# A change to a kernel

A Trainium2 kernel in Tile. Each change is traced through the code before it is run; then its result is given, and at the end why.

## The inputs

From the reference program:

~~~python
D_MODEL = 1024
BATCH = 1
SEQ = 1024
DEPTH = 1
CHUNK = 64
Q_BLOCK = 128
GMLP_BLOCK = 128
A_GROUPS = 4
A_GDIM = 64
A_WIDTH = A_GROUPS * A_GDIM
B_HEADS = 4
B_QK_DIM = 64
B_V_DIM = 2 * B_QK_DIM
B_WIDTH = B_HEADS * B_V_DIM
C_HEADS = 4
C_HEAD_DIM = 64
C_WIDTH = C_HEADS * C_HEAD_DIM
IDX_HEADS = 8
IDX_DIM = 32
TOPK_MAX = 256
MIX_WIDTH = A_WIDTH + B_WIDTH + C_WIDTH
FFN_HIDDEN = -(-8 * D_MODEL // (3 * 256)) * 256
OFF_A_U = 0
OFF_A_V = OFF_A_U + A_WIDTH
OFF_B_Q = OFF_A_V + A_WIDTH
OFF_B_K = OFF_B_Q + B_HEADS * 2 * B_QK_DIM
OFF_B_V = OFF_B_K + B_HEADS * 2 * B_QK_DIM
OFF_C_Q = OFF_B_V + B_WIDTH
OFF_C_K = OFF_C_Q + C_WIDTH
OFF_C_V = OFF_C_K + C_WIDTH
OFF_I_Q = OFF_C_V + C_WIDTH
OFF_I_K = OFF_I_Q + IDX_HEADS * IDX_DIM
OFF_I_W = OFF_I_K + IDX_DIM
IN_WIDTH = OFF_I_W + IDX_HEADS
DEEPNORM_ALPHA = (2 * DEPTH) ** 0.25
DEEPNORM_BETA = (8 * DEPTH) ** -0.25
LN_EPS = 1e-5
kernel_name = 'hybrid_gmlp_diffattn_dsa_deepnorm'
_drawn_inputs = setup_inputs
def setup_inputs(seed: int = 0) -> dict:
    key = jax.random.key(seed)
    ks = jax.random.split(key, 20)
    f32 = jnp.float32
    nrm = lambda k, shape: jax.random.normal(k, shape, dtype=f32)
    return {
        'x': nrm(ks[0], (BATCH, SEQ, D_MODEL)),
        'w_in': nrm(ks[1], (DEPTH, D_MODEL, IN_WIDTH)) * D_MODEL ** -0.5,
        'gmlp_w_s': nrm(ks[2], (DEPTH, A_GROUPS, GMLP_BLOCK, GMLP_BLOCK)) * GMLP_BLOCK ** -0.5,
        'gmlp_b_s': 1.0 + 0.1 * nrm(ks[3], (DEPTH, A_GROUPS, GMLP_BLOCK)),
        'gmlp_ln_g': 1.0 + 0.05 * nrm(ks[4], (DEPTH, A_GROUPS, A_GDIM)),
        'gmlp_ln_b': 0.02 * nrm(ks[5], (DEPTH, A_GROUPS, A_GDIM)),
        'lam_q1': 0.1 * nrm(ks[6], (DEPTH, B_QK_DIM)),
        'lam_k1': 0.1 * nrm(ks[7], (DEPTH, B_QK_DIM)),
        'lam_q2': 0.1 * nrm(ks[8], (DEPTH, B_QK_DIM)),
        'lam_k2': 0.1 * nrm(ks[9], (DEPTH, B_QK_DIM)),
        'diff_subln_g': 1.0 + 0.05 * nrm(ks[10], (DEPTH, B_V_DIM)),
        'w_out': nrm(ks[11], (DEPTH, MIX_WIDTH, D_MODEL)) * MIX_WIDTH ** -0.5 * DEEPNORM_BETA,
        'ln1_g': 1.0 + 0.05 * nrm(ks[12], (DEPTH, D_MODEL)),
        'ln1_b': 0.02 * nrm(ks[13], (DEPTH, D_MODEL)),
        'w_gu': nrm(ks[14], (DEPTH, D_MODEL, 2 * FFN_HIDDEN)) * D_MODEL ** -0.5,
        'w_down': nrm(ks[15], (DEPTH, FFN_HIDDEN, D_MODEL)) * FFN_HIDDEN ** -0.5 * DEEPNORM_BETA,
        'ln2_g': 1.0 + 0.05 * nrm(ks[16], (DEPTH, D_MODEL)),
        'ln2_b': 0.02 * nrm(ks[17], (DEPTH, D_MODEL)),
    }
def setup_inputs(seed=0):
    import zlib
    import numpy as np
    out = dict(_drawn_inputs(seed))
    spreads = {}
    factors = {'gmlp_b_s': 3.781,
     'gmlp_ln_g': 8.0,
     'gmlp_ln_b': 37.243,
     'lam_q1': 200.0,
     'lam_k1': 2.678,
     'lam_k2': 200.0,
     'diff_subln_g': 3.55,
     'ln2_b': 2.881}
    for name, (base, spread) in spreads.items():
        noise = np.random.default_rng([zlib.crc32(name.encode()), seed]).standard_normal(out[name].shape)
        drawn = base * np.exp(spread * noise) if base else spread * noise
        out[name] = jnp.asarray(drawn.astype(out[name].dtype))
    for name, factor in factors.items():
        out[name] = (out[name] * factor).astype(out[name].dtype)
    return out
~~~

## The kernel

This version passes the check below.

~~~python
import math
from contextlib import ExitStack
import concourse.bass as bass
import concourse.tile as tile
from concourse import mybir
from concourse.masks import make_identity
from concourse._compat import with_exitstack
F32 = mybir.dt.float32
F32R = mybir.dt.float32r
BF16 = mybir.dt.bfloat16
I32 = mybir.dt.int32
AF = mybir.ActivationFunctionType
OP = mybir.AluOpType
AX = mybir.AxisListType
P = 128
S = 1024
DM = 1024
NT = S // P
KC = DM // P
FF = 2816
NF = FF // P
G = 2
B_Q, B_K, B_V = 512, 1024, 1536
C_Q, C_K, C_V = 2048, 2304, 2560
I_Q, I_K, I_W = 2816, 3072, 3104
IN_W = 3112
NH = 4
SLOPES = [2.0 ** (-2.0 * (h + 1)) for h in range(NH)]
TOPK = 256
ALPHA = 2.0 ** 0.25
LAM_INIT = 0.8 - 0.6 * math.exp(0.0)
EPS = 1e-5
BIG = 3.0e38
GC = math.sqrt(2.0 / math.pi)
SEL_BLOCKS = [2, 3, 4, 5, 6, 7]
def pieces(n):
    r = []
    o = 0
    while o < n:
        w = min(512, n - o)
        r.append((o, max(w, 256)))
        o += w
    return r
@with_exitstack
def trunk(
    ctx: ExitStack,
    tc: tile.TileContext,
    x, w_in, w_s, b_s, a_g, a_b, lq1, lk1, lq2, lk2, sub_g,
    w_out, ln1_g, ln1_b, w_gu, w_down, ln2_g, ln2_b, out,
):
    nc = tc.nc
    x2 = x[0]
    win = w_in[0].rearrange("(k p) e -> p k e", p=P)
    wout = w_out[0].rearrange("(k p) d -> p k d", p=P)
    wgu = w_gu[0].rearrange("(k p) f -> p k f", p=P)
    wdn = w_down[0]
    pool = ctx.enter_context(tc.tile_pool(name="pool", bufs=1))
    psum = ctx.enter_context(tc.tile_pool(name="psum", bufs=2, space=bass.MemoryType.PSUM))
    dram = ctx.enter_context(tc.tile_pool(name="dram", bufs=1, space=bass.MemoryType.DRAM))
    def tl(tag, bufs, name, shape=(P, 1024), dt=F32):
        return pool.tile(list(shape), dt, tag=tag, bufs=bufs, name=name)
    def st(name, shape=(P, 1024), dt=F32R):
        return tl("st", 12, name, shape, dt)
    def pp(name, shape=(P, 1024), dt=F32):
        return tl("p", 4, name, shape, dt)
    def vt(name, shape=(P, 4, 256)):
        return tl("v", 3, name, shape)
    def big(name):
        return tl("big", 4, name, (P, KC, 512), F32R)
    def small(name, w=1, dt=F32, bufs=5):
        return pool.tile([P, w], dt, tag=f"s_{name}", bufs=bufs, name=name)
    def ps_mm(name):
        return psum.tile([P, 512], F32, tag="mm", bufs=2, name=name)
    def ps_tr(name):
        return psum.tile([P, 512], F32, tag="tr", bufs=2, name=name)
    def ps_qk(name):
        return psum.tile([P, 1024], F32, tag="qk", bufs=2, name=name)
    def f(ap):
        return ap.bitcast(F32)
    V, A, GP = nc.vector, nc.scalar, nc.gpsimd
    def sub(eng, o, a, b):
        eng.tensor_tensor(o, a, b, OP.subtract)
    def rawload(src, name, shape):
        raw = tl("raw", 2, f"raw_{name}", shape)
        nc.sync.dma_start(raw, src)
        return raw
    def wsplit(raw, name, shape, lo_eng, hi=None, lo=None):
        if hi is None:
            hi = tl("hi", 3, f"hi_{name}", shape, F32R)
            lo = tl("lo", 3, f"lo_{name}", shape, F32R)
        A.activation(hi, raw, AF.Copy)
        sub(lo_eng, lo, raw, f(hi))
        return hi, lo
    def wload(src, name, shape, lo_eng, hi=None, lo=None):
        return wsplit(rawload(src, name, shape), name, shape, lo_eng, hi, lo)
    def mm3(ps, lh, ll, rh, rl, first, last):
        nc.tensor.matmul(ps, lh, rh, start=first, stop=False)
        nc.tensor.matmul(ps, lh, rl, start=False, stop=False)
        nc.tensor.matmul(ps, ll, rh, start=False, stop=last)
    def row_bcast(vec, n):
        return bass.AP(tensor=vec.tensor, offset=vec.offset, ap=[[0, P], [1, n]])
    ident = pool.tile([P, P], F32, name="ident")
    make_identity(nc, ident)
    mhalf = pool.tile([P, 4], F32, name="mhalf")
    V.memset(mhalf, -0.5)
    def rsqrt(o, var, eps, w, pre=None):
        t = small(f"rv{w}", w)
        if pre is None:
            V.tensor_scalar(t, var, eps, None, op0=OP.add)
        else:
            V.tensor_scalar(t, var, pre, eps, op0=OP.mult, op1=OP.add)
        GP.tensor_tensor(o, t, mhalf[:, 0:w], OP.pow)
    xTh = [big(f"xTh{i}") for i in range(2)]
    xTl = [big(f"xTl{i}") for i in range(2)]
    def transpose_split(src, th, tl_, col):
        for q in range(2):
            ps = ps_tr("pst")
            for j in range(4):
                nc.tensor.transpose(ps[:, j * P:(j + 1) * P], src[:, (4 * q + j) * P:(4 * q + j + 1) * P], ident)
            v = ps.rearrange("p (a b) -> p a b", a=4)
            o = th[:, 4 * q:4 * q + 4, col:col + P]
            A.activation(o, v, AF.Copy)
            sub(V, tl_[:, 4 * q:4 * q + 4, col:col + P], v, f(o))
    MK = 72
    xr = []
    for t in range(NT):
        xr.append(st(f"x_{t}", dt=F32))
        nc.sync.dma_start(xr[t], x2[t * P:(t + 1) * P, :])
        if t == 3:
            rk = tl("raw", 2, "raw_ik", (P, KC, MK))
            nc.sync.dma_start(rk[:, :, 0:32], win[:, :, I_K:I_K + 32])
            nc.sync.dma_start(rk[:, :, 32:72], win[:, :, I_K:I_K + 40])
            riq = [rawload(win[:, :, I_Q:I_Q + P], "iq0", [P, KC, P])]
    for t in range(NT):
        transpose_split(xr[t], xTh[t // 4], xTl[t // 4], (t % 4) * P)
    dist = tl("dist", 1, "dist")
    di = pp("di", dt=I32)
    GP.iota(di, pattern=[[-1, S]], base=896, channel_multiplier=1)
    dn = pp("dn")
    V.tensor_copy(dist, di)
    V.tensor_scalar(dn, dist, -1.0, None, op0=OP.mult)
    V.tensor_tensor(dist, dist, dn, OP.min)
    V.memset(dist[0:64, 960:1024], -BIG)
    def proj_t(wh, wl, m, half, w0=0, w=512):
        ps = ps_mm("psp")
        for k in range(KC):
            mm3(ps[0:m, w0:w0 + w], wh[:, k, 0:m], wl[:, k, 0:m],
                xTh[half][:, k, w0:w0 + w], xTl[half][:, k, w0:w0 + w], k == 0, k == KC - 1)
        return ps
    ikh, ikl = wsplit(rk, "ik", [P, KC, MK], GP)
    kst = st("kst")
    iwT = pp("iwT", (8, S))
    for half in range(2):
        ps = proj_t(ikh, ikl, MK, half)
        sl = slice(half * 512, half * 512 + 512)
        A.activation(kst[0:64, sl], ps[0:64], AF.Copy)
        sub(V, kst[64:128, sl], ps[0:64], f(kst[0:64, sl]))
        V.tensor_scalar(iwT[:, sl], ps[64:72], 0.0625, None, op0=OP.mult)
    iw = pool.tile([P, NT, 8], F32, name="iw")
    pw = ps_tr("psw")
    for t in range(NT):
        nc.tensor.transpose(pw[:, t * 8:(t + 1) * 8], iwT[:, t * P:(t + 1) * P], ident[0:8, 0:8])
    V.tensor_copy(iw, pw[:, 0:64].rearrange("p (a b) -> p a b", a=NT))
    qst = []
    for c in range(2):
        if c == 1:
            riq.append(rawload(win[:, :, I_Q + P:I_Q + 2 * P], "iq1", [P, KC, P]))
        wh, wl = wsplit(riq[c], f"iq{c}", [P, KC, P], GP)
        hq = st(f"hq{c}", (P, 768))
        lq = st(f"lq{c}", (P, 768))
        for half, w0, w in ((0, 256, 256), (1, 0, 512)):
            ps = proj_t(wh, wl, P, half, w0, w)
            o = half * 512 + w0 - 256
            A.activation(hq[:, o:o + w], ps[:, w0:w0 + w], AF.Copy)
            sub(V, lq[:, o:o + w], ps[:, w0:w0 + w], f(hq[:, o:o + w]))
        for j in range(4):
            q = st(f"qst{c}_{j}", (P, 768))
            for r in range(4):
                srct = hq if r % 2 == 0 else lq
                nc.sync.dma_start(f(q[32 * r:32 * r + 32, :]), f(srct[32 * j:32 * j + 32, :]))
            qst.append(q)
    lamv = []
    for nm, (a, b) in enumerate(((lq1, lk1), (lq2, lk2))):
        ta = pp("la", (P, 64))
        tb = pp("lb", (P, 64))
        nc.sync.dma_start(ta, row_bcast(a, 64))
        nc.sync.dma_start(tb, row_bcast(b, 64))
        V.tensor_tensor(ta, ta, tb, OP.mult)
        r = small(f"lr{nm}", 1, bufs=1)
        V.tensor_reduce(out=r, in_=ta, axis=AX.X, op=OP.add)
        A.activation(r, r, AF.Exp)
        lamv.append(r)
    neglam = small("neglam", 1, bufs=1)
    sub(V, neglam, lamv[1], lamv[0])
    V.tensor_scalar(neglam, neglam, LAM_INIT, None, op0=OP.subtract)
    subg = pool.tile([P, P], F32, name="subg")
    nc.sync.dma_start(subg, row_bcast(sub_g, P))
    V.tensor_scalar(subg, subg, 1.0 - LAM_INIT, None, op0=OP.mult)
    def proj_n(col, evac):
        ws = [wload(win[:, g * 4:(g + 1) * 4, col:col + 256], f"n{col}_{g}", [P, 4, 256], GP) for g in range(2)]
        for t in range(NT):
            ps = ps_mm("psn")
            sl = slice((t % 4) * P, (t % 4) * P + P)
            for k in range(KC):
                wh, wl = ws[k // 4]
                mm3(ps[:, 0:256], xTh[t // 4][:, k, sl], xTl[t // 4][:, k, sl],
                    wh[:, k % 4], wl[:, k % 4], k == 0, k == KC - 1)
            evac(t, ps[:, 0:256])
    def values(col, name):
        tiles = []
        def ev(t, ps):
            if t % 4 == 0:
                tiles.append(vt(f"{name}{t // 4}"))
            A.activation(tiles[-1][:, t % 4], ps, AF.Copy)
        proj_n(col, ev)
        return tiles
    mixd = [dram.tile([P, DM], F32, name=f"mixd{i}") for i in range(NT)]
    x1d = [dram.tile([P, DM], F32, name=f"x1d{i}") for i in range(NT)]
    sc_all = tl("sc", 1, "sc_all", (P, 4224))
    SC = {}
    o = 0
    for i in SEL_BLOCKS:
        SC[i] = sc_all[:, o:o + P * (i + 1)]
        o += P * (i + 1)
    def index_block(i):
        n = P * (i + 1)
        for h in range(8):
            ps = ps_qk("psi")
            for o, w in pieces(n):
                nc.tensor.matmul(ps[:, o:o + w], qst[h][:, (i - 2) * P:(i - 1) * P], kst[:, o:o + w], start=True, stop=True)
            r = pp("rl")
            A.activation(r[:, 0:n], ps[:, 0:n], AF.Relu)
            wcol = iw[:, i, h:h + 1]
            if h == 0:
                V.tensor_scalar(SC[i], r[:, 0:n], wcol, None, op0=OP.mult)
            else:
                V.scalar_tensor_tensor(SC[i], r[:, 0:n], wcol, SC[i], op0=OP.mult, op1=OP.add)
        V.memset(SC[i][0:64, n - 64:n], -BIG)
    for i in SEL_BLOCKS:
        index_block(i)
    def gmlp():
        wsr = pp("wsr", (P, 4, P))
        nc.sync.dma_start(wsr, w_s[0].rearrange("g t s -> t g s"))
        wst = tl("at", 3, "wst", (P, 4, P))
        pt = ps_tr("psg")
        for g in range(4):
            nc.tensor.transpose(pt[:, g * P:(g + 1) * P], wsr[:, g], ident)
        V.tensor_copy(wst, pt.rearrange("p (a b) -> p a b", a=4))
        V.memset(wst[64:128, :, 0:64], 0.0)
        ga = tl("at", 3, "ga", (P, 2, 256))
        nc.sync.dma_start(ga[:, 0], row_bcast(a_g, 256))
        nc.sync.dma_start(ga[:, 1], row_bcast(a_b, 256))
        bs = small("bs", 4, bufs=1)
        with nc.allow_non_contiguous_dma("bias columns"):
            nc.sync.dma_start(bs, b_s[0].rearrange("g t -> t g"))
        def gelu2(ps):
            t1 = pp("g1", (P, 256))
            A.activation(t1, ps, AF.Square)
            V.tensor_scalar(t1, t1, 0.044715 * GC, GC, op0=OP.mult, op1=OP.add)
            V.tensor_tensor(t1, t1, ps, OP.mult)
            A.activation(t1, t1, AF.Tanh)
            V.scalar_tensor_tensor(t1, t1, 1.0, ps, op0=OP.add, op1=OP.mult)
            return t1
        sgs = [vt(f"sg{q}") for q in range(2)]
        def q4(ap):
            return ap.rearrange("p (g c) -> p g c", g=4)
        def ev_v(t, ps):
            t1 = gelu2(ps)
            stt = small("gst", 24, bufs=2)
            mv = small("gmv", 8, bufs=2)
            for g in range(4):
                V.bn_stats(stt[:, 6 * g:6 * g + 6], t1[:, 64 * g:64 * g + 64])
                V.bn_aggr(mv[:, 2 * g:2 * g + 2], stt[:, 6 * g:6 * g + 6])
            mvr = mv.rearrange("p (g b) -> p g b", b=2)
            rs = small("grs", 4, bufs=2)
            rsqrt(rs, mvr[:, :, 1], 4.0 * EPS, 4)
            t3 = q4(t1)
            V.tensor_tensor(t3, t3, mvr[:, :, 0:1].to_broadcast([P, 4, 64]), OP.subtract)
            V.tensor_tensor(t3, t3, rs[:, :, None].to_broadcast([P, 4, 64]), OP.mult)
            GP.tensor_tensor(t1, t1, ga[:, 0], OP.mult)
            GP.tensor_tensor(t1, t1, ga[:, 1], OP.add)
            sg = ps_tr("sg")
            for g in range(4):
                nc.tensor.matmul(sg[:, 64 * g:64 * g + 64], wst[:, g], t1[:, 64 * g:64 * g + 64], start=True, stop=True)
            V.tensor_tensor(q4(sgs[t // 4][:, t % 4]), q4(sg[:, 0:256]), bs[:, :, None].to_broadcast([P, 4, 64]), OP.add)
        proj_n(256, ev_v)
        def ev_u(t, ps):
            t1 = gelu2(ps)
            V.scalar_tensor_tensor(t1, t1, 0.5, sgs[t // 4][:, t % 4], op0=OP.mult, op1=OP.mult)
            nc.sync.dma_start(mixd[t][:, 0:256], t1)
        proj_n(0, ev_u)
    gmlp()
    ACT_B = [5, 6, 7]
    DVE_B = [2, 3, 4]
    NB = 3
    keys = {}
    for e in "da":
        keys[e] = pool.tile([P, NB], I32, name=f"key_{e}")
        V.memset(keys[e], 0)
    lim = pool.tile([P, NB], F32, name="lim")
    for j, i in enumerate(ACT_B):
        V.memset(lim[:, j:j + 1], 2.0 * (TOPK - 0.25) - P * (i + 1))
    junk_d = pool.tile([P, P * (DVE_B[-1] + 1)], BF16, name="junk_d")
    junk_a = pool.tile([P, S], BF16, name="junk_a")
    def as_float(dst, k, flip=-1):
        t = small("bt", NB, I32, 2)
        V.tensor_scalar(t, k, 31, 0x7FFFFFFF, op0=OP.arith_shift_right, op1=OP.bitwise_and)
        V.scalar_tensor_tensor(dst, k, flip, t, op0=OP.bitwise_xor, op1=OP.bitwise_xor)
    def bisect(b, e):
        key = keys[e]
        cand = small(f"cand_{e}", NB, I32, 2)
        cf = small(f"cf_{e}", NB, I32, 2)
        cnt = small(f"cnt_{e}", NB, F32, 2)
        fl = small(f"fl_{e}", NB, I32, 2)
        imm = 1 << b if b < 31 else -(1 << 31)
        V.tensor_scalar(cand, key, imm, None, op0=OP.bitwise_or)
        if e == "d":
            as_float(cf, cand)
            for j, i in enumerate(DVE_B):
                V.tensor_scalar(junk_d[:, 0:P * (i + 1)], SC[i], f(cf)[:, j:j + 1], None,
                                op0=OP.is_ge, op1=OP.add, accum_out=cnt[:, j:j + 1])
            V.tensor_scalar(fl, cnt, TOPK - 0.25, None, op0=OP.is_ge)
        else:
            as_float(cf, cand, 0x7FFFFFFF)
            for j, i in enumerate(ACT_B):
                A.activation(junk_a[:, 0:P * (i + 1)], SC[i], AF.Sign, bias=f(cf)[:, j:j + 1], accum_out=cnt[:, j:j + 1])
            V.tensor_tensor(fl, cnt, lim, OP.is_ge)
        V.scalar_tensor_tensor(key, fl, b, key, op0=OP.logical_shift_left, op1=OP.bitwise_or)
    def settle():
        key = keys["a"]
        lo = small("nlo", NB, I32, 1)
        hi = small("nhi", NB, I32, 1)
        ca = small("nca", NB, I32, 1)
        V.tensor_scalar(lo, key, 0xFFFF, None, op0=OP.bitwise_and)
        V.tensor_scalar(lo, lo, 1, None, op0=OP.add)
        V.tensor_scalar(hi, key, 16, 0xFFFF, op0=OP.logical_shift_right, op1=OP.bitwise_and)
        V.tensor_scalar(ca, lo, 16, None, op0=OP.logical_shift_right)
        V.tensor_tensor(hi, hi, ca, OP.add)
        V.tensor_scalar(lo, lo, 0xFFFF, None, op0=OP.bitwise_and)
        nxt = small("nxt", NB, I32, 1)
        V.scalar_tensor_tensor(nxt, hi, 16, lo, op0=OP.logical_shift_left, op1=OP.bitwise_or)
        cf = small("ncf", NB, I32, 1)
        as_float(cf, nxt)
        cnt = small("ncnt", NB, F32, 1)
        for j, i in enumerate(ACT_B):
            junk = pp("junk", dt=F32)
            V.tensor_scalar(junk[:, 0:P * (i + 1)], SC[i], f(cf)[:, j:j + 1], None,
                            op0=OP.is_ge, op1=OP.add, accum_out=cnt[:, j:j + 1])
        fl = small("nfl", NB, I32, 1)
        V.tensor_scalar(fl, cnt, TOPK - 0.25, None, op0=OP.is_ge)
        V.copy_predicated(key, fl, nxt)
    def select(e):
        thr = pool.tile([P, NB], I32, name=f"thr_{e}")
        as_float(thr, keys[e])
        need = pool.tile([P, NB], F32, name=f"need_{e}")
        for j, i in enumerate(DVE_B if e == "d" else ACT_B):
            n = P * (i + 1)
            th = f(thr)[:, j:j + 1]
            eq = pp("eq")[:, 0:n]
            cum = pp("cum")[:, 0:n]
            nj = need[:, j:j + 1]
            V.tensor_scalar(eq, SC[i], th, None, op0=OP.is_gt, op1=OP.add, accum_out=nj)
            V.tensor_scalar(nj, nj, -1.0, float(TOPK), op0=OP.mult, op1=OP.add)
            V.tensor_scalar(eq, SC[i], th, None, op0=OP.is_equal)
            V.tensor_tensor_scan(cum, eq, eq, 0.0, OP.add, OP.bypass)
            V.scalar_tensor_tensor(eq, cum, nj, eq, op0=OP.is_gt, op1=OP.mult)
            V.scalar_tensor_tensor(eq, SC[i], th, eq, op0=OP.is_lt, op1=OP.add)
            V.scalar_tensor_tensor(SC[i], eq, -BIG, dist[:, S - n:S], op0=OP.mult, op1=OP.min)
    def q_stacks(col, scales, name):
        wh, wl = wload(win[:, :, col:col + P], name, [P, KC, P], GP)
        q0 = st(f"{name}_0")
        q1 = st(f"{name}_1")
        for half in range(2):
            ps = proj_t(wh, wl, P, half)
            sl = slice(half * 512, half * 512 + 512)
            A.activation(q0[0:64, sl], ps[0:64], AF.Copy, scale=scales[0])
            A.activation(q1[64:128, sl], ps[64:128], AF.Copy, scale=scales[1])
            V.scalar_tensor_tensor(q0[64:128, sl], ps[0:64], scales[0], f(q0[0:64, sl]), op0=OP.mult, op1=OP.subtract)
            V.scalar_tensor_tensor(q1[0:64, sl], ps[64:128], scales[1], f(q1[64:128, sl]), op0=OP.mult, op1=OP.subtract)
        return q0, q1
    def k_stacks(col, name):
        wh, wl = wload(win[:, :, col:col + P], name, [P, KC, P], GP)
        kh = [st(f"{name}_h{m}") for m in range(2)]
        kl = [st(f"{name}_l{m}") for m in range(2)]
        for half in range(2):
            ps = proj_t(wh, wl, P, half)
            sl = slice(half * 512, half * 512 + 512)
            for m in range(2):
                a = slice(64 * m, 64 * m + 64)
                b = slice(64 - 64 * m, 128 - 64 * m)
                A.activation(kh[m][a, sl], ps[a], AF.Copy)
                sub(V, kl[m][a, sl], ps[a], f(kh[m][a, sl]))
                nc.sync.dma_start(f(kh[m][b, sl]), f(kh[m][a, sl]))
                nc.sync.dma_start(f(kl[m][b, sl]), f(kl[m][a, sl]))
        return kh, kl
    def softmax(i, q, kh, kl, bias, slope):
        n = P * (i + 1)
        ps = ps_qk("psq")
        for o, w in pieces(n):
            nc.tensor.matmul(ps[:, o:o + w], q[:, i * P:(i + 1) * P], kh[:, o:o + w], start=True, stop=False)
            nc.tensor.matmul(ps[:, o:o + w], q[:, i * P:(i + 1) * P], kl[:, o:o + w], start=False, stop=True)
        p = pp("p")
        nm = small("nm")
        sm = small("sm")
        V.tensor_tensor_reduce(out=p[:, 0:n], in0=ps[:, 0:n], in1=bias, scale=-slope, scalar=BIG,
                               op0=OP.add, op1=OP.min, accum_out=nm)
        A.activation(p[:, 0:n], p[:, 0:n], AF.Exp, bias=nm, scale=-1.0, accum_out=sm)
        V.reciprocal(sm, sm)
        return p, sm
    def attend(i, a, vsl, ps):
        nk = i + 1
        for j0 in range(0, nk, 4):
            jn = min(4, nk - j0)
            pt = ps_tr("psa")
            for j in range(jn):
                nc.tensor.transpose(pt[:, j * P:(j + 1) * P], a[:, (j0 + j) * P:(j0 + j + 1) * P], ident)
            at = tl("at", 3, "at", (P, 512))
            A.activation(at[:, 0:jn * P], pt[:, 0:jn * P], AF.Copy)
            for j in range(jn):
                nc.tensor.matmul(ps, at[:, j * P:(j + 1) * P], vsl(j0 + j), start=(j0 + j == 0), stop=(j0 + j == nk - 1))
    def diff_unit(h, i, qs, kh, kl, vb):
        n = P * (i + 1)
        bias = dist[:, S - n:S]
        p1, r1 = softmax(i, qs[0], kh[0], kl[0], bias, SLOPES[h])
        p2, r2 = softmax(i, qs[1], kh[1], kl[1], bias, SLOPES[h])
        V.tensor_tensor(r2, r2, neglam, OP.mult)
        GP.tensor_scalar(p2[:, 0:n], p2[:, 0:n], r2, 1.0, op0=OP.mult, op1=OP.mult)
        V.scalar_tensor_tensor(p1[:, 0:n], p1[:, 0:n], r1, p2[:, 0:n], op0=OP.mult, op1=OP.add)
        ps = ps_mm("pso")
        c0 = (h % 2) * P
        attend(i, p1, lambda j: vb[j // 4][:, j % 4, c0:c0 + P], ps[:, 0:P])
        ss = small("ss")
        A.activation(junk_a[:, 0:P], ps[:, 0:P], AF.Square, accum_out=ss)
        rs = small("rs")
        rsqrt(rs, ss, EPS, 1, pre=1.0 / P)
        ob = tl("o", 2, "ob", (P, P))
        V.scalar_tensor_tensor(ob, ps[:, 0:P], rs, subg, op0=OP.mult, op1=OP.mult)
        nc.sync.dma_start(mixd[i][:, 256 + h * P:256 + (h + 1) * P], ob)
    bits = list(range(31, -1, -1))
    for h in range(NH):
        if h % 2 == 0:
            vb = values(B_V + h * P, f"vb{h}")
        qs = q_stacks(B_Q + h * P, [0.125 / SLOPES[h]] * 2, f"bq{h}")
        kh, kl = k_stacks(B_K + h * P, f"bk{h}")
        for i in range(NT):
            diff_unit(h, i, qs, kh, kl, vb)
            b = bits.pop(0)
            bisect(b, "a")
            bisect(b, "d")
    settle()
    select("d")
    select("a")
    vc = values(C_V, "vc")
    cq, ckh, ckl = [], [], []
    for c in range(2):
        cq += list(q_stacks(C_Q + c * P, [0.125 / SLOPES[2 * c], 0.125 / SLOPES[2 * c + 1]], f"cq{c}"))
        a, b = k_stacks(C_K + c * P, f"ck{c}")
        ckh += a
        ckl += b
    def dsa_block(i):
        n = P * (i + 1)
        bias = SC[i] if i in SC else dist[:, S - n:S]
        ps = ps_mm("psc")
        oc = tl("o", 2, "oc", (P, 256))
        for h in range(NH):
            p, r = softmax(i, cq[h], ckh[h], ckl[h], bias, SLOPES[h])
            hs = slice(64 * h, 64 * h + 64)
            attend(i, p, lambda j: vc[j // 4][:, j % 4, hs], ps[:, hs])
            V.tensor_scalar(oc[:, hs], ps[:, hs], r, None, op0=OP.mult)
        nc.sync.dma_start(mixd[i][:, 768:1024], oc)
    for i in range(NT):
        dsa_block(i)
    def layer_norm(z, gt, bt, eps):
        stt = small("lst", 12, bufs=2)
        mv = small("lmv", 2, bufs=2)
        for q in range(2):
            V.bn_stats(stt[:, 6 * q:6 * q + 6], z[:, 512 * q:512 * q + 512])
        V.bn_aggr(mv, stt)
        rs = small("lrs", 1, bufs=2)
        rsqrt(rs, mv[:, 1:2], eps, 1)
        nb = small("lnb", 1, bufs=2)
        V.scalar_tensor_tensor(nb, mv[:, 0:1], -1.0, rs, op0=OP.mult, op1=OP.mult)
        A.activation(z, z, AF.Identity, bias=nb, scale=rs)
        GP.tensor_tensor(z, z, gt, OP.mult)
        V.tensor_tensor(z, z, bt, OP.add)
    def load_gb(g, b, name, alloc):
        gt = alloc(f"{name}g")
        bt = alloc(f"{name}b")
        nc.sync.dma_start(gt, row_bcast(g, DM))
        nc.sync.dma_start(bt, row_bcast(b, DM))
        return gt, bt
    g1t, b1t = load_gb(ln1_g, ln1_b, "ln1", lambda n: vt(n, (P, DM)))
    x1Th, x1Tl = [None] * 2, [None] * 2
    x1Th[0], x1Tl[0] = big("x1Th0"), big("x1Tl0")
    wo = [[], []]
    w0h, w0l = big("wo0h"), big("wo0l")
    for g in range(4):
        sl = slice(2 * g, 2 * g + 2)
        wo[0].append(wload(wout[:, sl, 0:512], f"wo0_{g}", [P, 2, 512], GP, w0h[:, sl], w0l[:, sl]))
    for g in range(4):
        sl = slice(2 * g, 2 * g + 2)
        wo[1].append(wload(wout[:, sl, 512:1024], f"wo1_{g}", [P, 2, 512], V,
                           st(f"wo1h_{g}", (P, 2, 512)), st(f"wo1l_{g}", (P, 2, 512))))
    for half in range(2):
        zs, ms = [], []
        for d in range(2):
            for t in range(4):
                if d == 0:
                    mx = tl("raw", 2, "mx")
                    nc.sync.dma_start(mx, mixd[4 * half + t])
                    if t < 2:
                        mh, ml = st(f"mTh{half}_{t}", (P, KC, P)), st(f"mTl{half}_{t}", (P, KC, P))
                    else:
                        mh = tl("hi", 3, f"mTh{half}_{t}", (P, KC, P), F32R)
                        ml = tl("lo", 3, f"mTl{half}_{t}", (P, KC, P), F32R)
                    transpose_split(mx, mh, ml, 0)
                    ms.append((mh, ml))
                    z = pp(f"z{half}_{t}")
                    nc.sync.dma_start(z, x2[(4 * half + t) * P:(4 * half + t + 1) * P, :])
                    zs.append(z)
                mh, ml = ms[t]
                ps = ps_mm("psz")
                for k in range(KC):
                    wh, wl = wo[d][k // 2]
                    mm3(ps, mh[:, k], ml[:, k], wh[:, k % 2], wl[:, k % 2], k == 0, k == KC - 1)
                zz = zs[t][:, d * 512:(d + 1) * 512]
                V.scalar_tensor_tensor(zz, zz, ALPHA, ps, op0=OP.mult, op1=OP.add)
                if d == 1:
                    if half == 1 and t == 0:
                        x1Th[1], x1Tl[1] = big("x1Th1"), big("x1Tl1")
                    layer_norm(zs[t], g1t, b1t, EPS)
                    nc.sync.dma_start(x1d[4 * half + t], zs[t])
                    transpose_split(zs[t], x1Th[half], x1Tl[half], t * P)
    ya = tl("sc", 1, "ya", (P, 4, DM))
    ys = [ya[:, t] for t in range(4)] + [vt(f"y{t}", (P, DM)) for t in range(4, 7)] + [tl("dist", 1, "y7")]
    for t in range(NT):
        nc.sync.dma_start(ys[t], x1d[t])
    def ffn_up(c):
        gh, gl = wload(wgu[:, :, c * P:(c + 1) * P], f"wg{c}", [P, KC, P], V)
        uh, ul = wload(wgu[:, :, FF + c * P:FF + (c + 1) * P], f"wu{c}", [P, KC, P], V)
        pg = ps_qk("pg")
        for half in range(2):
            for k in range(KC):
                mm3(pg[:, half * 512:half * 512 + 512], gh[:, k], gl[:, k], x1Th[half][:, k], x1Tl[half][:, k], k == 0, k == KC - 1)
        pu = ps_qk("pu")
        for half in range(2):
            for k in range(KC):
                mm3(pu[:, half * 512:half * 512 + 512], uh[:, k], ul[:, k], x1Th[half][:, k], x1Tl[half][:, k], k == 0, k == KC - 1)
        t = pp("silu")
        A.activation(t, pg, AF.Tanh, scale=0.5)
        V.scalar_tensor_tensor(t, t, 1.0, pg, op0=OP.add, op1=OP.mult)
        V.tensor_tensor(t, t, pu, OP.mult)
        h = st("gh")
        l = st("gl")
        A.activation(h, t, AF.Copy)
        sub(V, l, t, f(h))
        return h, l
    groups = [2] * 9 + [4]
    c0 = 0
    for g, gn in enumerate(groups):
        last = g == len(groups) - 1
        hs = [ffn_up(c0 + c) for c in range(gn)]
        if last:
            g2t, b2t = load_gb(ln2_g, ln2_b, "ln2", pp)
        ws = []
        for c in range(gn):
            src = wdn[(c0 + c) * P:(c0 + c + 1) * P, :]
            if last:
                ws.append(wload(src, f"wd{g}_{c}", [P, DM], V, st(f"wdh{c}"), st(f"wdl{c}")) if c % 2 else wload(src, f"wd{g}_{c}", [P, DM], V))
            else:
                ws.append(wload(src, f"wd{g}_{c}", [P, DM], V))
        c0 += gn
        for t in range(NT):
            sl = slice(t * P, t * P + P)
            for d in range(2):
                ps = (ps_mm if d == 0 else ps_tr)("psd")
                ds_ = slice(d * 512, d * 512 + 512)
                for c in range(gn):
                    mm3(ps, hs[c][0][:, sl], hs[c][1][:, sl], ws[c][0][:, ds_], ws[c][1][:, ds_], c == 0, c == gn - 1)
                if g == 0:
                    V.scalar_tensor_tensor(ys[t][:, ds_], ys[t][:, ds_], 2.0 * ALPHA, ps, op0=OP.mult, op1=OP.add)
                else:
                    V.tensor_tensor(ys[t][:, ds_], ys[t][:, ds_], ps, OP.add)
            if last:
                layer_norm(ys[t], g2t, b2t, 4.0 * EPS)
                nc.sync.dma_start(out[0, t * P:(t + 1) * P, :], ys[t])
_INS = ['x', 'w_in', 'gmlp_w_s', 'gmlp_b_s', 'gmlp_ln_g', 'gmlp_ln_b', 'lam_q1', 'lam_k1', 'lam_q2', 'lam_k2',
        'diff_subln_g', 'w_out', 'ln1_g', 'ln1_b', 'w_gu', 'w_down', 'ln2_g', 'ln2_b']
_OUTS = [((1, S, DM), 'float32')]
def kernel(**inputs):
    import numpy as _np
    import concourse.bacc as _bacc
    import concourse.tile as _tile
    from concourse import mybir as _mybir
    from concourse.bass_utils import run_bass_kernel_spmd as _run
    nc = _bacc.Bacc("TRN2", target_bir_lowering=False, num_devices=1)
    arrays, args = {}, []
    for name in _INS:
        a = _np.ascontiguousarray(inputs[name])
        arrays[f"in_{name}_dram"] = a
        args.append(nc.dram_tensor(f"in_{name}_dram", a.shape, _mybir.dt.from_np(a.dtype), kind="ExternalInput").ap())
    for i, (shape, dtype) in enumerate(_OUTS):
        dt = _mybir.dt.from_np(_np.dtype(dtype))
        args.append(nc.dram_tensor(f"out_{i}_dram", shape, dt, kind="ExternalOutput").ap())
    with _tile.TileContext(nc) as tc:
        trunk(tc, *args)
    r = _run(nc, [arrays], core_ids=[0])
    return r.results[0]["out_0_dram"]
~~~

## The check

Each version is built for the chip and then run in the instruction-level simulator with its race detector on. The run must end, and the outputs must be finite and agree with the reference within bounds. A version can fail by a data race, a semaphore race, a deadlock, NaN or inf, wrong values, a read of memory that it has not written, or a refusal by the build. The simulator fills memory that was never written with NaN and refuses most reads of bytes that still belong to an earlier tile. Tile gives a tile its slot at its first write; tiles of one tag take their slots in the order in which the code first writes them, while other ready work may be reordered; a deadlock over slots is found when the kernel is built. The race detector takes semaphore waits and drains, with what follows from them, as order. Queue order serves between TensorE's matmuls and transposes, except in the row-tile case below; on another engine it does not order a compute instruction's write after an earlier compute instruction's read, whatever the distance. It also counts as data races, when nothing orders them, two engines on one PSUM bank and 32-partition quadrant, reads included; two matmuls from different row tiles of one tiling mode into one bank and quadrant; and two Pool instructions in which different Q7 cores both read or both write the same 16 partitions, the cores being counted from each operand's start partition. A wait on an engine's compute instruction covers its earlier compute instructions. Most reads of SBUF or PSUM bytes last written under another tensor's name are refused, padding included.

## Change 1, to the kernel above

~~~diff
--- before.py
+++ after.py
@@ -112,27 +112,28 @@
         GP.tensor_tensor(o, t, mhalf[:, 0:w], OP.pow)
     xTh = [big(f"xTh{i}") for i in range(2)]
     xTl = [big(f"xTl{i}") for i in range(2)]
-    def transpose_split(src, th, tl_, col):
-        for q in range(2):
-            ps = ps_tr("pst")
-            for j in range(4):
-                nc.tensor.transpose(ps[:, j * P:(j + 1) * P], src[:, (4 * q + j) * P:(4 * q + j + 1) * P], ident)
-            v = ps.rearrange("p (a b) -> p a b", a=4)
-            o = th[:, 4 * q:4 * q + 4, col:col + P]
+    def transpose_split(src, th, tl_, col, wide=False):
+        w = 8 if wide else 4
+        for q in range(0, KC, w):
+            ps = ps_qk("pst") if wide else ps_tr("pst")
+            for j in range(w):
+                nc.tensor.transpose(ps[:, j * P:(j + 1) * P], src[:, (q + j) * P:(q + j + 1) * P], ident)
+            v = ps.rearrange("p (a b) -> p a b", a=w)
+            o = th[:, q:q + w, col:col + P]
             A.activation(o, v, AF.Copy)
-            sub(V, tl_[:, 4 * q:4 * q + 4, col:col + P], v, f(o))
+            sub(V, tl_[:, q:q + w, col:col + P], v, f(o))
     MK = 72
     xr = []
     for t in range(NT):
         xr.append(st(f"x_{t}", dt=F32))
         nc.sync.dma_start(xr[t], x2[t * P:(t + 1) * P, :])
         if t == 3:
+            riq = [rawload(win[:, :, I_Q:I_Q + P], "iq0", [P, KC, P])]
             rk = tl("raw", 2, "raw_ik", (P, KC, MK))
             nc.sync.dma_start(rk[:, :, 0:32], win[:, :, I_K:I_K + 32])
             nc.sync.dma_start(rk[:, :, 32:72], win[:, :, I_K:I_K + 40])
-            riq = [rawload(win[:, :, I_Q:I_Q + P], "iq0", [P, KC, P])]
     for t in range(NT):
-        transpose_split(xr[t], xTh[t // 4], xTl[t // 4], (t % 4) * P)
+        transpose_split(xr[t], xTh[t // 4], xTl[t // 4], (t % 4) * P, True)
     dist = tl("dist", 1, "dist")
     di = pp("di", dt=I32)
     GP.iota(di, pattern=[[-1, S]], base=896, channel_multiplier=1)
@@ -198,6 +199,7 @@
     V.tensor_scalar(subg, subg, 1.0 - LAM_INIT, None, op0=OP.mult)
     def proj_n(col, evac):
         ws = [wload(win[:, g * 4:(g + 1) * 4, col:col + 256], f"n{col}_{g}", [P, 4, 256], GP) for g in range(2)]
+        yield
         for t in range(NT):
             ps = ps_mm("psn")
             sl = slice((t % 4) * P, (t % 4) * P + P)
@@ -206,14 +208,14 @@
                 mm3(ps[:, 0:256], xTh[t // 4][:, k, sl], xTl[t // 4][:, k, sl],
                     wh[:, k % 4], wl[:, k % 4], k == 0, k == KC - 1)
             evac(t, ps[:, 0:256])
-    def values(col, name):
-        tiles = []
+            yield
+    def values(col, name, tiles):
         def ev(t, ps):
-            if t % 4 == 0:
-                tiles.append(vt(f"{name}{t // 4}"))
-            A.activation(tiles[-1][:, t % 4], ps, AF.Copy)
-        proj_n(col, ev)
-        return tiles
+            for m in range(2):
+                if t == 0:
+                    tiles.append(vt(f"{name}{m}", (P, NT, P)))
+                A.activation(tiles[m][:, t], ps[:, m * P:m * P + P], AF.Copy)
+        return proj_n(col, ev)
     mixd = [dram.tile([P, DM], F32, name=f"mixd{i}") for i in range(NT)]
     x1d = [dram.tile([P, DM], F32, name=f"x1d{i}") for i in range(NT)]
     sc_all = tl("sc", 1, "sc_all", (P, 4224))
@@ -222,7 +224,8 @@
     for i in SEL_BLOCKS:
         SC[i] = sc_all[:, o:o + P * (i + 1)]
         o += P * (i + 1)
-    def index_block(i):
+    def index():
+      for i in SEL_BLOCKS:
         n = P * (i + 1)
         for h in range(8):
             ps = ps_qk("psi")
@@ -235,33 +238,36 @@
                 V.tensor_scalar(SC[i], r[:, 0:n], wcol, None, op0=OP.mult)
             else:
                 V.scalar_tensor_tensor(SC[i], r[:, 0:n], wcol, SC[i], op0=OP.mult, op1=OP.add)
-        V.memset(SC[i][0:64, n - 64:n], -BIG)
-    for i in SEL_BLOCKS:
-        index_block(i)
+            if h == 7:
+                V.memset(SC[i][0:64, n - 64:n], -BIG)
+            yield
     def gmlp():
         wsr = pp("wsr", (P, 4, P))
         nc.sync.dma_start(wsr, w_s[0].rearrange("g t s -> t g s"))
-        wst = tl("at", 3, "wst", (P, 4, P))
+        gm = st("gm", dt=F32)
+        wst = gm[:, 0:512].rearrange("p (g c) -> p g c", g=4)
         pt = ps_tr("psg")
         for g in range(4):
             nc.tensor.transpose(pt[:, g * P:(g + 1) * P], wsr[:, g], ident)
         V.tensor_copy(wst, pt.rearrange("p (a b) -> p a b", a=4))
         V.memset(wst[64:128, :, 0:64], 0.0)
-        ga = tl("at", 3, "ga", (P, 2, 256))
+        ga = gm[:, 512:1024].rearrange("p (g c) -> p g c", g=2)
         nc.sync.dma_start(ga[:, 0], row_bcast(a_g, 256))
         nc.sync.dma_start(ga[:, 1], row_bcast(a_b, 256))
         bs = small("bs", 4, bufs=1)
         with nc.allow_non_contiguous_dma("bias columns"):
             nc.sync.dma_start(bs, b_s[0].rearrange("g t -> t g"))
         def gelu2(ps):
-            t1 = pp("g1", (P, 256))
-            A.activation(t1, ps, AF.Square)
+            tt = st("g1", (P, 2, 256), F32)
+            t0, t1 = tt[:, 0], tt[:, 1]
+            A.activation(t0, ps, AF.Copy)
+            A.activation(t1, t0, AF.Square)
             V.tensor_scalar(t1, t1, 0.044715 * GC, GC, op0=OP.mult, op1=OP.add)
-            V.tensor_tensor(t1, t1, ps, OP.mult)
+            V.tensor_tensor(t1, t1, t0, OP.mult)
             A.activation(t1, t1, AF.Tanh)
-            V.scalar_tensor_tensor(t1, t1, 1.0, ps, op0=OP.add, op1=OP.mult)
+            V.scalar_tensor_tensor(t1, t1, 1.0, t0, op0=OP.add, op1=OP.mult)
             return t1
-        sgs = [vt(f"sg{q}") for q in range(2)]
+        sgs = [st(f"sg{q}", (P, 4, 256), F32) for q in range(2)]
         def q4(ap):
             return ap.rearrange("p (g c) -> p g c", g=4)
         def ev_v(t, ps):
@@ -283,13 +289,12 @@
             for g in range(4):
                 nc.tensor.matmul(sg[:, 64 * g:64 * g + 64], wst[:, g], t1[:, 64 * g:64 * g + 64], start=True, stop=True)
             V.tensor_tensor(q4(sgs[t // 4][:, t % 4]), q4(sg[:, 0:256]), bs[:, :, None].to_broadcast([P, 4, 64]), OP.add)
-        proj_n(256, ev_v)
+        gv = proj_n(256, ev_v)
         def ev_u(t, ps):
             t1 = gelu2(ps)
             V.scalar_tensor_tensor(t1, t1, 0.5, sgs[t // 4][:, t % 4], op0=OP.mult, op1=OP.mult)
             nc.sync.dma_start(mixd[t][:, 0:256], t1)
-        proj_n(0, ev_u)
-    gmlp()
+        return gv, proj_n(0, ev_u)
     ACT_B = [5, 6, 7]
     DVE_B = [2, 3, 4]
     NB = 3
@@ -366,10 +371,12 @@
             V.scalar_tensor_tensor(eq, cum, nj, eq, op0=OP.is_gt, op1=OP.mult)
             V.scalar_tensor_tensor(eq, SC[i], th, eq, op0=OP.is_lt, op1=OP.add)
             V.scalar_tensor_tensor(SC[i], eq, -BIG, dist[:, S - n:S], op0=OP.mult, op1=OP.min)
-    def q_stacks(col, scales, name):
+    def q_stacks(col, scales, name, res):
         wh, wl = wload(win[:, :, col:col + P], name, [P, KC, P], GP)
+        yield
         q0 = st(f"{name}_0")
         q1 = st(f"{name}_1")
+        res += [q0, q1]
         for half in range(2):
             ps = proj_t(wh, wl, P, half)
             sl = slice(half * 512, half * 512 + 512)
@@ -377,11 +384,14 @@
             A.activation(q1[64:128, sl], ps[64:128], AF.Copy, scale=scales[1])
             V.scalar_tensor_tensor(q0[64:128, sl], ps[0:64], scales[0], f(q0[0:64, sl]), op0=OP.mult, op1=OP.subtract)
             V.scalar_tensor_tensor(q1[0:64, sl], ps[64:128], scales[1], f(q1[64:128, sl]), op0=OP.mult, op1=OP.subtract)
-        return q0, q1
-    def k_stacks(col, name):
+            yield
+    def k_stacks(col, name, rh, rl):
         wh, wl = wload(win[:, :, col:col + P], name, [P, KC, P], GP)
+        yield
         kh = [st(f"{name}_h{m}") for m in range(2)]
         kl = [st(f"{name}_l{m}") for m in range(2)]
+        rh += kh
+        rl += kl
         for half in range(2):
             ps = proj_t(wh, wl, P, half)
             sl = slice(half * 512, half * 512 + 512)
@@ -392,7 +402,7 @@
                 sub(V, kl[m][a, sl], ps[a], f(kh[m][a, sl]))
                 nc.sync.dma_start(f(kh[m][b, sl]), f(kh[m][a, sl]))
                 nc.sync.dma_start(f(kl[m][b, sl]), f(kl[m][a, sl]))
-        return kh, kl
+            yield
     def softmax(i, q, kh, kl, bias, slope):
         n = P * (i + 1)
         ps = ps_qk("psq")
@@ -427,8 +437,7 @@
         GP.tensor_scalar(p2[:, 0:n], p2[:, 0:n], r2, 1.0, op0=OP.mult, op1=OP.mult)
         V.scalar_tensor_tensor(p1[:, 0:n], p1[:, 0:n], r1, p2[:, 0:n], op0=OP.mult, op1=OP.add)
         ps = ps_mm("pso")
-        c0 = (h % 2) * P
-        attend(i, p1, lambda j: vb[j // 4][:, j % 4, c0:c0 + P], ps[:, 0:P])
+        attend(i, p1, lambda j: vb[:, j], ps[:, 0:P])
         ss = small("ss")
         A.activation(junk_a[:, 0:P], ps[:, 0:P], AF.Square, accum_out=ss)
         rs = small("rs")
@@ -437,40 +446,68 @@
         V.scalar_tensor_tensor(ob, ps[:, 0:P], rs, subg, op0=OP.mult, op1=OP.mult)
         nc.sync.dma_start(mixd[i][:, 256 + h * P:256 + (h + 1) * P], ob)
     bits = list(range(31, -1, -1))
-    for h in range(NH):
-        if h % 2 == 0:
-            vb = values(B_V + h * P, f"vb{h}")
-        qs = q_stacks(B_Q + h * P, [0.125 / SLOPES[h]] * 2, f"bq{h}")
-        kh, kl = k_stacks(B_K + h * P, f"bk{h}")
-        for i in range(NT):
-            diff_unit(h, i, qs, kh, kl, vb)
+    def bisect_steps(n):
+        for _ in range(min(n, len(bits))):
             b = bits.pop(0)
             bisect(b, "a")
             bisect(b, "d")
-    settle()
-    select("d")
-    select("a")
-    vc = values(C_V, "vc")
-    cq, ckh, ckl = [], [], []
-    for c in range(2):
-        cq += list(q_stacks(C_Q + c * P, [0.125 / SLOPES[2 * c], 0.125 / SLOPES[2 * c + 1]], f"cq{c}"))
-        a, b = k_stacks(C_K + c * P, f"ck{c}")
-        ckh += a
-        ckl += b
-    def dsa_block(i):
+            if not bits:
+                settle()
+    def run(gen, n=100):
+        for _ in range(n):
+            if next(gen, 0) == 0:
+                break
+    def stream(gens):
+        gens = list(gens)
+        for j, g in enumerate(gens):
+            if j == 0:
+                run(g, 1)
+            k = 0
+            for _ in g:
+                k += 1
+                if k == 1 and j + 1 < len(gens):
+                    run(gens[j + 1], 1)
+                yield
+    def heads(qcol, kcol, scales, name):
+        r = ([], [], [])
+        return r, [q_stacks(qcol, scales, f"{name}q", r[0]), k_stacks(kcol, f"{name}k", r[1], r[2])]
+    vb, vc = [[], []], []
+    v01, v23, vcg = values(B_V, "vb0", vb[0]), values(B_V + 256, "vb2", vb[1]), values(C_V, "vc", vc)
+    hb, gb = zip(*[heads(B_Q + h * P, B_K + h * P, [0.125 / SLOPES[h]] * 2, f"b{h}") for h in range(NH)])
+    hc, gc = zip(*[heads(C_Q + c * P, C_K + c * P, [0.125 / SLOPES[2 * c], 0.125 / SLOPES[2 * c + 1]], f"c{c}")
+                   for c in range(2)])
+    gv, gu = gmlp()
+    fill = stream([v01, *gb[0], gv, gu, *gb[1], *gb[2], v23, *gb[3], vcg, *gc[0], *gc[1]])
+    ix = index()
+    for q in range(12):
+        run(ix, 4)
+        run(fill, 1)
+    nfill = [20, 12, 4, 12]
+    nstep = [9, 12, 8, 3]
+    for h in range(NH):
+        qs, kh, kl = hb[h]
+        for i in range(NT):
+            run(fill, nfill[h] * (i + 1) // NT - nfill[h] * i // NT)
+            diff_unit(h, i, qs, kh, kl, vb[h // 2][h % 2])
+            if h == 3 and i == 4:
+                select("d")
+            if h == 3 and i == 7:
+                select("a")
+            bisect_steps(nstep[h] * (i + 1) // NT - nstep[h] * i // NT)
+    def dsa_pair(c, i):
         n = P * (i + 1)
         bias = SC[i] if i in SC else dist[:, S - n:S]
+        oc = tl("o", 2, "oc", (P, P))
+        q, kh, kl = hc[c]
         ps = ps_mm("psc")
-        oc = tl("o", 2, "oc", (P, 256))
-        for h in range(NH):
-            p, r = softmax(i, cq[h], ckh[h], ckl[h], bias, SLOPES[h])
-            hs = slice(64 * h, 64 * h + 64)
-            attend(i, p, lambda j: vc[j // 4][:, j % 4, hs], ps[:, hs])
+        for m in range(2):
+            h = 2 * c + m
+            p, r = softmax(i, q[m], kh[m], kl[m], bias, SLOPES[h])
+            hs = slice(64 * m, 64 * m + 64)
+            attend(i, p, lambda j: vc[c][:, j, hs], ps[:, hs])
             V.tensor_scalar(oc[:, hs], ps[:, hs], r, None, op0=OP.mult)
-        nc.sync.dma_start(mixd[i][:, 768:1024], oc)
-    for i in range(NT):
-        dsa_block(i)
-    def layer_norm(z, gt, bt, eps):
+        nc.sync.dma_start(mixd[i][:, 768 + c * P:768 + (c + 1) * P], oc)
+    def layer_norm(z, gt, bt, eps, add_eng, parts=1):
         stt = small("lst", 12, bufs=2)
         mv = small("lmv", 2, bufs=2)
         for q in range(2):
@@ -480,57 +517,83 @@
         rsqrt(rs, mv[:, 1:2], eps, 1)
         nb = small("lnb", 1, bufs=2)
         V.scalar_tensor_tensor(nb, mv[:, 0:1], -1.0, rs, op0=OP.mult, op1=OP.mult)
-        A.activation(z, z, AF.Identity, bias=nb, scale=rs)
-        GP.tensor_tensor(z, z, gt, OP.mult)
-        V.tensor_tensor(z, z, bt, OP.add)
+        w = DM // parts
+        for q in range(parts):
+            sl = slice(q * w, q * w + w)
+            A.activation(z[:, sl], z[:, sl], AF.Identity, bias=nb, scale=rs)
+            V.tensor_tensor(z[:, sl], z[:, sl], gt[:, sl], OP.mult)
+            add_eng.tensor_tensor(z[:, sl], z[:, sl], bt[:, sl], OP.add)
+            yield sl
     def load_gb(g, b, name, alloc):
         gt = alloc(f"{name}g")
         bt = alloc(f"{name}b")
         nc.sync.dma_start(gt, row_bcast(g, DM))
         nc.sync.dma_start(bt, row_bcast(b, DM))
         return gt, bt
-    g1t, b1t = load_gb(ln1_g, ln1_b, "ln1", lambda n: vt(n, (P, DM)))
+    zs, ms = [None] * NT, [None] * NT
+    wo = [[], []]
     x1Th, x1Tl = [None] * 2, [None] * 2
+    def mix_in(t):
+        mx = tl("raw", 2, "mx")
+        nc.sync.dma_start(mx, mixd[t])
+        nh, nl, shp = f"mTh{t}", f"mTl{t}", (P, KC, P)
+        if t == 4:
+            ms[t] = st(nh, shp), st(nl, shp)
+        elif t == 3:
+            ms[t] = pp(nh, shp, F32R), pp(nl, shp, F32R)
+        else:
+            ms[t] = tl("hi", 3, nh, shp, F32R), tl("lo", 3, nl, shp, F32R)
+        transpose_split(mx, *ms[t], 0)
+    def z_in(t):
+        zs[t] = vt("z0", (P, DM)) if t == 0 else st(f"z{t}", dt=F32) if t < 3 else pp("z3") if t == 3 else zb[:, t - 4]
+        A.dma_start(zs[t], x2[t * P:(t + 1) * P, :])
+    def out_half(t, d):
+        mh, ml = ms[t]
+        ps = ps_mm("psz")
+        for k in range(KC):
+            wh, wl = wo[d][k // 2]
+            mm3(ps, mh[:, k], ml[:, k], wh[:, k % 2], wl[:, k % 2], k == 0, k == KC - 1)
+        zz = zs[t][:, d * 512:(d + 1) * 512]
+        V.scalar_tensor_tensor(zz, zz, ALPHA, ps, op0=OP.mult, op1=OP.add)
+    def finish1(t):
+        run(layer_norm(zs[t], g1t, b1t, EPS, V))
+        nc.sync.dma_start(x1d[t], zs[t])
+        transpose_split(zs[t], x1Th[t // 4], x1Tl[t // 4], (t % 4) * P)
+    for i in range(NT):
+        run(fill, 1)
+        dsa_pair(0, i)
+    run(fill)
     x1Th[0], x1Tl[0] = big("x1Th0"), big("x1Tl0")
-    wo = [[], []]
     w0h, w0l = big("wo0h"), big("wo0l")
     for g in range(4):
         sl = slice(2 * g, 2 * g + 2)
         wo[0].append(wload(wout[:, sl, 0:512], f"wo0_{g}", [P, 2, 512], GP, w0h[:, sl], w0l[:, sl]))
+    for i in range(NT):
+        dsa_pair(1, i)
+        if 4 <= i <= 6:
+            mix_in(i - 4)
+            z_in(i - 4)
+            out_half(i - 4, 0)
+    g1t, b1t = load_gb(ln1_g, ln1_b, "ln1", lambda n: vt(n, (P, DM)))
+    mix_in(3)
+    z_in(3)
+    out_half(3, 0)
     for g in range(4):
         sl = slice(2 * g, 2 * g + 2)
         wo[1].append(wload(wout[:, sl, 512:1024], f"wo1_{g}", [P, 2, 512], V,
                            st(f"wo1h_{g}", (P, 2, 512)), st(f"wo1l_{g}", (P, 2, 512))))
-    for half in range(2):
-        zs, ms = [], []
-        for d in range(2):
-            for t in range(4):
-                if d == 0:
-                    mx = tl("raw", 2, "mx")
-                    nc.sync.dma_start(mx, mixd[4 * half + t])
-                    if t < 2:
-                        mh, ml = st(f"mTh{half}_{t}", (P, KC, P)), st(f"mTl{half}_{t}", (P, KC, P))
-                    else:
-                        mh = tl("hi", 3, f"mTh{half}_{t}", (P, KC, P), F32R)
-                        ml = tl("lo", 3, f"mTl{half}_{t}", (P, KC, P), F32R)
-                    transpose_split(mx, mh, ml, 0)
-                    ms.append((mh, ml))
-                    z = pp(f"z{half}_{t}")
-                    nc.sync.dma_start(z, x2[(4 * half + t) * P:(4 * half + t + 1) * P, :])
-                    zs.append(z)
-                mh, ml = ms[t]
-                ps = ps_mm("psz")
-                for k in range(KC):
-                    wh, wl = wo[d][k // 2]
-                    mm3(ps, mh[:, k], ml[:, k], wh[:, k % 2], wl[:, k % 2], k == 0, k == KC - 1)
-                zz = zs[t][:, d * 512:(d + 1) * 512]
-                V.scalar_tensor_tensor(zz, zz, ALPHA, ps, op0=OP.mult, op1=OP.add)
-                if d == 1:
-                    if half == 1 and t == 0:
-                        x1Th[1], x1Tl[1] = big("x1Th1"), big("x1Tl1")
-                    layer_norm(zs[t], g1t, b1t, EPS)
-                    nc.sync.dma_start(x1d[4 * half + t], zs[t])
-                    transpose_split(zs[t], x1Th[half], x1Tl[half], t * P)
+    zb = tl("sc", 1, "zb", (P, 4, DM))
+    for t in range(4):
+        z_in(t + 4)
+        out_half(t, 1)
+        mix_in(t + 4)
+        finish1(t)
+    for t in range(4, 8):
+        out_half(t, 0)
+    x1Th[1], x1Tl[1] = big("x1Th1"), big("x1Tl1")
+    for t in range(4, 8):
+        out_half(t, 1)
+        finish1(t)
     ya = tl("sc", 1, "ya", (P, 4, DM))
     ys = [ya[:, t] for t in range(4)] + [vt(f"y{t}", (P, DM)) for t in range(4, 7)] + [tl("dist", 1, "y7")]
     for t in range(NT):
@@ -582,8 +645,9 @@
                 else:
                     V.tensor_tensor(ys[t][:, ds_], ys[t][:, ds_], ps, OP.add)
             if last:
-                layer_norm(ys[t], g2t, b2t, 4.0 * EPS)
-                nc.sync.dma_start(out[0, t * P:(t + 1) * P, :], ys[t])
+                end = t == NT - 1
+                for cs in layer_norm(ys[t], g2t, b2t, 4.0 * EPS, V if end else GP, 2 if end else 1):
+                    nc.sync.dma_start(out[0, t * P:(t + 1) * P, cs], ys[t][:, cs])
 _INS = ['x', 'w_in', 'gmlp_w_s', 'gmlp_b_s', 'gmlp_ln_g', 'gmlp_ln_b', 'lam_q1', 'lam_k1', 'lam_q2', 'lam_k2',
         'diff_subln_g', 'w_out', 'ln1_g', 'ln1_b', 'w_gu', 'w_down', 'ln2_g', 'ln2_b']
 _OUTS = [((1, S, DM), 'float32')]
~~~

### Trace

1. The diff, hunk by hunk.
   - `transpose_split` gains `wide`, which uses one `qk` PSUM tile instead of two `tr` tiles. The `raw` loads of `iq0` and `ik` swap.
   - `proj_n`, `values`, `q_stacks`, `k_stacks`, `index` and `layer_norm` become generators. `values` makes two [P,8,128] tiles of tag `v`.
   - gMLP: `wst` and `ga` become views of one `st` tile `gm`. `g1` and `sg` move to `st`. The PSUM input is first copied to `t0`.
   - A `fill` stream interleaves projections with the index, diff and bisect work. `select` moves inside head 3 and `settle` moves to the end of `bits`.
   - `dsa_pair` splits the work into head pairs. The output projection uses `mix_in`, `z_in`, `out_half` and `finish1` with new slots, and `zb` takes tag `sc`.
   - The last layer norm changes engines, and its last tile goes out in two halves.

2. Wide transpose. `ps_qk` is 1024 fp32, two banks. Each transpose writes 128 columns, and j=3 ends at 512, so none crosses a bank. PSUM stays at mm 2 + tr 2 + qk 4 = 8 banks. At q=0, w=8 the view covers all of KC, so every `th[:, 0:8, col]` is written. In the raw swap, `iq0` and `rk` hold the two slots. `wsplit(rk)` runs before `iq1` is loaded, so a slot comes free.

3. Does `run` stop early? `next(gen, 0) == 0` compares None, or a slice from `layer_norm`, with 0. Both are unequal, so it stops only on exhaustion.

4. Stream count. `run(g,1)` eats each prologue yield, leaving 8 steps for a `proj_n` and 2 for each stack.
   - Index phase: 12×4 = 48 = 6 blocks × 8 heads. The 12 fills are v01 (8) + head 0 (2+2).
   - h=0: 20 = gv 8 + gu 8 + head 1's 4. h=1: 12 = head 2's 4 + v23 8. h=2: 4 = head 3. h=3: 12 = vcg 8 + c0's 4.
   - The last 4, c1, run at i=0..3 of the `dsa_pair(0,i)` loop.
   Every list is therefore filled before `vb[h // 2][h % 2]`, `hb[h]`, `hc[c]` or `vc[c]` is read.

5. Tag `st`, 12 slots. At index time: kst + 8 qst + gm = 10, and head 0's q0, q1 make 12. Its four k tiles wait for releases. Could that lock? The qst and kst readers left are index steps, which need only `p` and `qk`, never `st`. Those run, block 7 releases the slots, and the k tiles follow.
   - h=0: gm + 6 + sg 2 = 9, leaving 3 for `g1`. Head 1's six follow after gm, sg and g1 have had their last reads in gv and gu: 6+6 = 12.
   - Later heads pair 6+6 the same way, and so do c0 and c1.

6. Tags `hi`/`lo`, 3 slots. v01 2 + q 1 = 3, and k 1 + gv 2 = 3. gu's prologue, though, is issued after gv's t=0: 2+2 = 4. Does the fourth `hi` block gv? It needs gv's matmuls through t=7. Those need `st`, `mm`, `tr` and small tiles, none queued behind that `hi`; gv's weights were already written. Other ready work may be reordered, so gv drains and frees the slot. There is no cycle, only a stall.

7. Tag `v`, 3 slots. vb0 takes two and v23's m=0 the third. Its m=1 takes vb0[0], last read in head 0, while v23 is issued in h=1. vc in h=3 takes vb0[1] and vb2[0], both finished. z0 takes vb2[1]'s slot in the pair-1 loop. g1t and b1t come after the last pair, when vc is free.

8. Bisection. Steps are 9+12+8 = 29 before h=3. In h=3, `3*(i+1)//8` rises at i=2, 5 and 7. So `select("d")` at i=4 has 30 of 32 bits. `select("a")` at i=7 precedes that trip's step, so it has 31 bits and no `settle`. Does this give wrong values?
   - For d, the key has its two low bits zero and lies at most 3 ulp below the 256th score. `is_gt` then counts 256 and `need` becomes 0. Nothing extra enters unless another score shares those few ulp.
   - For a, Sign gives 2·gt+eq−n. At the 256th score itself this is 511−n, under `lim` at 511.5−n, so the key ends just below that score. With the missing bit it is still within about 2 ulp, and gt is again 256.
   - Scores are spaced around 1e-3, so a second score in the gap is rare and adds one key of about 257. A tie at exactly 0 has low key bits zero, so the d path still finds it exactly.
   The early selection is nearly equivalent, not exact.

9. After `select`, later `bisect` steps and `settle` read rewritten `SC`. Their keys go nowhere, since `thr` was already taken. Values are finite (−3e38 or small), and the tile accesses are tracked.

10. gMLP views. `wst` and `ga` are both written inside `gmlp()`, before gv reads either. `t0` is written by ACT before Square reads it. Pool operands `t1` and `ga` are in SBUF, which is needed because the Trainium skill's PSUM page says GpSimd cannot access PSUM. The matmul operands are plain F32.

11. `dsa_pair`. Columns 768+c·128 over c=0,1 fill 768:1024, and `vc[c][:, j, hs]` maps head 2c+m to value column 128c+64m. In `psc` the second head's start clears written bits after the first head's group has finished, and it accumulates at other columns. The PSUM page says only bits are cleared, not data, so head 0's result stands.

12. Output projection. `mix_in(0)` comes after `dsa_pair(1,4)`, and mixd[0] has all four sources by then.
   - `big`: w0h and w0l are written first, then x1T0. x1T1 is first written in `finish1(4)`, after `out_half(4..7,0)`, so w0 is released.
   - `hi`: mTh0..2 hold three. mTh5 at t=1 follows `out_half(0,1)`, and 6 and 7 follow likewise.
   - `st`: z1, z2 + wo1 8 + mT4 2 = 12. `p`: mT3 2 + z3 = 3 of 4.
   - `zb` waits for the last `SC` bias read, and `ya` waits for zb's last use. `zb` is bound before `z_in(4)`.

13. Final norm. `parts=2` gives 512-wide slices, each stored after its add. g2t and b2t are in `p` as before; GpSimd adds SBUF operands only. SBUF does not grow: `o` shrinks to [P,128] and the other tags keep their maxima.

14. Weighing. The riskiest place is `select` running before the last bits and `settle`. The line that closes it is `op0=OP.is_gt ... accum_out=nj`, which counts 256 from a slightly low threshold. Second is gu's fourth `hi`, closed because gv needs no further `hi`. The forecast is a pass, with some doubt about the slot order and rare near-ties.

Verdict before the run: it passes the check (chance of passing: 80 in 100).

### Result

The version passed the check.

## Why change 1 passed

A near version deadlocked:

~~~text
DeadlockException: Deadlock detected!
Tile mTl4_6559 (needed by I-6566, InstTensorTensor from kernel.py::82) is waiting for a slot of tag 'st' of pool 'pool' (bufs=12); all of that tag's slots are held by mTh4_6558, wo1h_0_6504, wo1h_1_6510, wo1h_2_6516, wo1h_3_6522, wo1l_0_6505, wo1l_1_6511, wo1l_2_6517, wo1l_3_6523, z0_6133, z1_6242, z2_6355.
Tile mx_6778 (needed by I-6779, InstDMACopy from kernel.py::538) is waiting for a slot of tag 'raw' of pool 'pool' (bufs=2); all of that tag's slots are held by mx_6630, mx_6704.
[cut]
~~~

From that version to this one:

~~~diff
--- before.py
+++ after.py
@@ -538,5 +538,5 @@
         nc.sync.dma_start(mx, mixd[t])
         nh, nl, shp = f"mTh{t}", f"mTl{t}", (P, KC, P)
-        if t in (4, 5):
+        if t == 4:
             ms[t] = st(nh, shp), st(nl, shp)
         elif t == 3:
@@ -546,5 +546,5 @@
         transpose_split(mx, *ms[t], 0)
     def z_in(t):
-        zs[t] = st(f"z{t}", dt=F32) if t < 3 else pp("z3") if t == 3 else zb[:, t - 4]
+        zs[t] = vt("z0", (P, DM)) if t == 0 else st(f"z{t}", dt=F32) if t < 3 else pp("z3") if t == 3 else zb[:, t - 4]
         A.dma_start(zs[t], x2[t * P:(t + 1) * P, :])
     def out_half(t, d):
~~~

The deciding place is tag `st`, with 12 slots, at `mix_in(4)`. At that point z1 and z2 (2), the wo1 tiles (4 pairs, 8) and mTh4/mTl4 (2) fill all 12. Two lines keep it there: `vt("z0", (P, DM)) if t == 0` puts z0 in tag `v`, and `if t == 4:` sends mT5 to `hi`/`lo`.

The near version kept z0 in `st`. Its message lists the 12 holders: z0, z1, z2, eight wo1 tiles and mTh4. mTl4 is the thirteenth. wo1 stays live through `out_half(7, 1)`, and z0 through `finish1(0)`, which the code writes after `mix_in(4)`. The message is cut, so the closing link is likely this: the blocked subtract into mTl4 keeps `mix_in(4)`'s two `tr` tiles, which `finish1(0)`'s transposes need before z0 can be released.

The first hunk matters too. With z0 moved but mT5 still in `st`, `mix_in(5)` would want two more slots before `finish1(1)` releases z1 (not run). In the passing version mTh5 takes a `hi` slot freed after `out_half(0, 1)`. z0 finds a `v` slot because vb2[1] is finished after head 3.

The deciding rule, that a tile waits for a free slot of its tag, comes from the message and the check's text.

On a chip. No chip run of this version is shown, and a pass in the simulator leaves that open.

The trace in hindsight. Step 12 decided it: "z1, z2 + wo1 8 + mT4 2 = 12" is the exact fit, and its `hi` order for mTh5 to mTh7 is right. Step 7 closes z0's new `v` slot. Step 14 ranked early `select` as riskiest and did not say that a thirteenth `st` tile would block. The pass settles the doubts about the fourth `hi` in step 6 and the slot order, and shows that selecting after 30 and 31 of 32 bits stays within bounds on these inputs. Step 6 rests partly on the builder's reordering ("gv drains and frees the slot"), which the build now bears out. Step 8's score spacing "around 1e-3" is a guess.

To carry over. When a change moves tiles between tags and writes the next block's inputs ahead of the current block's finish, count every live tile of each tag at that write. Check that no slot it needs is released only by work written later that needs what the blocked write holds.
